# A change to a kernel

A Trainium2 kernel in Tile. Each change is traced through the code before it is run; then its result is given, and at the end why.

## The inputs

From the reference program:

~~~python
D_MODEL = 1024
BATCH = 1
SEQ = 256
DEPTH = 2
GRID_W = 64
CTX_LEN = 256
N_EVEN = (DEPTH + 1) // 2
N_ODD = DEPTH // 2
HEAD_DIM = 64
ATTN_HEADS = (D_MODEL // 2) // HEAD_DIM
ATTN_KV_HEADS = ATTN_HEADS // 4
ATTN_GROUP = ATTN_HEADS // ATTN_KV_HEADS
WINDOW = 128
ATTN_BLOCK = 128
ROPE_BASE = 10000.0
HGRN_EXPAND = 128
HGRN_WIDTH = D_MODEL // 2
HGRN_HEADS = HGRN_WIDTH // HGRN_EXPAND
HGRN_DK = HGRN_EXPAND
HGRN_DV = HGRN_EXPAND
CHUNK = 64
RET_HEADS = 4
RET_DK = D_MODEL // RET_HEADS
RET_DV = 2 * RET_DK
RET_BASE = 10000.0
FFN_HIDDEN = -(-8 * D_MODEL // (3 * 256)) * 256
A_Q = ATTN_HEADS * HEAD_DIM
A_KV = ATTN_KV_HEADS * HEAD_DIM
EVEN_PARTS = (('a_q', A_Q), ('a_k', A_KV), ('a_v', A_KV), ('b_q', HGRN_WIDTH), ('b_ff', HGRN_WIDTH),
              ('b_fb', HGRN_WIDTH), ('b_i', HGRN_WIDTH), ('b_g', HGRN_WIDTH))
EVEN_IN = A_Q + 2 * A_KV + 5 * HGRN_WIDTH
EVEN_OUT = A_Q + HGRN_HEADS * HGRN_DV
ODD_OUT = RET_HEADS * RET_DV
EPS = 1e-6
DN_HEADS = 8
def setup_inputs(seed=0):
    out = dict(first_inputs(seed))
    for name, value in second_inputs(seed + 1).items():
        if name != "x":
            out[name + "_2"] = value
    return out
def setup_inputs(seed=0):
    import zlib
    import numpy as np
    out = dict(_drawn_inputs(seed))
    spreads = {}
    factors = {'norm_g': 4.031,
     'attn_qk_norm_g': 8.0,
     'attn_sink': 8.0,
     'hgrn_out_norm_g': 8.0,
     'hgrn_lb': 8.0,
     'norm_mix_2': 4.818,
     'dn_norm_2': 7.643,
     'swa_q_norm_2': 8.0,
     'swa_k_norm_2': 8.0,
     'swa_sinks_2': 3.885,
     'norm_ffn_2': 3.041,
     'ffn_conv_b_2': 5.245}
    for name, (base, spread) in spreads.items():
        noise = np.random.default_rng([zlib.crc32(name.encode()), seed]).standard_normal(out[name].shape)
        drawn = base * np.exp(spread * noise) if base else spread * noise
        out[name] = jnp.asarray(drawn.astype(out[name].dtype))
    for name, factor in factors.items():
        out[name] = (out[name] * factor).astype(out[name].dtype)
    return out
~~~

## The kernel

This version passes the check below. Parts that the changes do not touch are left out, as marked.

~~~python
from contextlib import ExitStack, contextmanager
import numpy as np
import concourse.bass as bass
import concourse.tile as tile
from concourse import mybir
from concourse.ap import AP
from concourse._compat import with_exitstack
F32 = mybir.dt.float32
F32R = mybir.dt.float32r
I32 = mybir.dt.int32
AF = mybir.ActivationFunctionType
ALU = mybir.AluOpType
AX = mybir.AxisListType
PSUM = bass.MemoryType.PSUM
P = 128
D = 1024
NEG = -1.0e30
EPS = 1e-6
FFH = 2816
NFB = FFH // P
def _consts():
    c = {}
# ... lines 23 to 38 left out
    c["rmask"] = f(np.tile((np.arange(512) % 64 != 0)[None], (P, 1)))
# ... lines 40 to 43 left out
    for tb in range(2):
# ... lines 45 to 48 left out
    c["pinv"] = np.tile(pinv[None], (P, 1))
    groups = {"even": [k for k in c if k in ("rmask",) or k[:4] in ("acos", "asin")],
              "lev": [k for k in c if k.startswith("lev")]}
    groups["main"] = [k for k in c if not any(k in g for g in groups.values())]
    cols, arrs = {}, {}
    for g, names in groups.items():
        off = 0
        for k in names:
            cols[k] = (off, off + c[k].shape[1])
            off += c[k].shape[1]
        arrs[g] = np.ascontiguousarray(np.concatenate([c[k] for k in names], 1).astype(np.float32))
# ... lines 60 to 77 left out
_COLS, _ARRS = _consts()
def _rev(ap):
    dims = [list(d) for d in ap.ap]
    s, n = dims[-1]
    dims[-1] = [-s, n]
    return AP(ap.tensor, ap.offset + s * (n - 1), dims)
class Net:
    def __init__(self, ctx, tc, I, out):
        self.ctx, self.tc, self.nc, self.I, self.out = ctx, tc, tc.nc, I, out
        self.n = 0
        e = ctx.enter_context
        self.cp = e(tc.tile_pool(name="cp", bufs=1, reuse_waits="tile"))
        self.wp = e(tc.tile_pool(name="wp", bufs=2))
        self.st = e(tc.tile_pool(name="st", bufs=4))
        self.mpool = e(tc.tile_pool(name="mp", bufs=1, reuse_waits="tile"))
        self.gran, self.pool_every = 0, 4
    def t(self, pool, shape, dtype=F32, tag=None, bufs=None):
        self.n += 1
        kw = {} if bufs is None else {"bufs": bufs}
        return pool.tile(list(shape), dtype, tag=tag or f"u{self.n}", name=f"{tag or 'u'}_{self.n}", **kw)
    @contextmanager
    def psum(self, **banks):
        assert sum(banks.values()) == 8
        self.n += 1
        self.banks = banks
        with self.tc.tile_pool(name=f"ps{self.n}", bufs=1, space=PSUM, reuse_waits="tile") as self.ps:
            for tag in ("acc", "mod", "rc", "sm"):
                if tag in banks:
                    self.bank(tag)
            yield
    def bank(self, tag):
        if tag not in self.banks:
            tag = "acc" if tag == "mod" else "sm"
        return self.t(self.ps, [P, 512], tag=tag, bufs=self.banks[tag])
    def acc(self):
        return self.bank("acc")
    def sm(self):
        return self.bank("sm")
    def rc(self):
        return self.bank("rc")
    def sw(self):
        return self.bank("mod")
    def col(self, w=1, tag="col"):
        return self.t(self.st, [P, w], tag=f"{tag}{w}", bufs=8 if w == 1 else 3)
    def const(self, pool, group):
        a = _ARRS[group]
        ct = self.t(pool, a.shape, I32 if a.dtype == np.int32 else F32, tag=f"k_{group}", bufs=1)
        self.nc.sync.dma_start(ct, self.I[f"k_{group}"])
        return ct
    def c(self, name, group=None):
        a, b = _COLS[name]
        return (self.cmain if group is None else group)[:, a:b]
    def rsqrt(self, ss, w, scale):
        v = self.col(w, "rv")
        self.nc.gpsimd.tensor_scalar(v, ss, scale, EPS, ALU.mult, ALU.add)
        r = self.col(w, "rr")
        self.nc.gpsimd.tensor_tensor(r, v, self.neghalf[:, 0:w], ALU.pow)
        return r
    def split(self, hi, lo, src, lo_eng=None):
        self.nc.scalar.copy(hi, src)
        (lo_eng or self.nc.vector).tensor_tensor(lo, src, hi.bitcast(F32), ALU.subtract)
# ... lines 139 to 141 left out
        raw = v(self.t(self.wp, [P, 1024], tag="raw", bufs=4))
# ... lines 143 to 151 left out
    def mm3(self, out, ah, al, bh, bl, start, stop):
        mm = self.nc.tensor.matmul
        mm(out, lhsT=ah, rhs=bh, start=start, stop=False)
        mm(out, lhsT=ah, rhs=bl, start=False, stop=False)
        mm(out, lhsT=al, rhs=bh, start=False, stop=stop)
    def proj_tm(self, h, tbs, w, c0, cw, evac, rows=None, kbs=None, tail=0):
        kbs = list(range(w.shape[0] // P)) if kbs is None else list(kbs)
        per = min(len(kbs), 1024 // cw)
        outer = tail * per >= len(kbs)
        accs = {} if outer else {tb: self.acc() for tb in tbs}
        k0s = list(range(0, len(kbs), per))
        def load(k0):
            ks = kbs[k0:k0 + per]
            if rows is not None:
                srcs = rows(ks, c0, cw)
            else:
                s = w[ks[0] * P:(ks[-1] + 1) * P, c0:c0 + cw].rearrange("(k p) n -> p k n", p=P)
                srcs = [(0, P, 0, len(ks), s)]
            wh, wl = self.wload(srcs, len(ks), cw)
            return [(k, wh[:, j, :], wl[:, j, :]) for j, k in enumerate(ks)]
        def mul(tb, n, k, wh, wl):
            hh, hl = h(k)
            s = slice(n * P, n * P + P)
            self.mm3(accs[tb][:, :cw], hh[:, s], hl[:, s], wh, wl, k == kbs[0], k == kbs[-1])
        cut = len(k0s) - tail
        for k0 in k0s[:cut]:
            for kw in load(k0):
                for n, tb in enumerate(tbs):
                    mul(tb, n, *kw)
        last = [kw for k0 in k0s[cut:] for kw in load(k0)]
        for n, tb in enumerate(tbs):
            if outer:
                accs[tb] = self.acc()
            for kw in last:
                mul(tb, n, *kw)
            evac(tb, accs[tb][:, :cw])
    def proj_narrow(self, h, tbs, w, c0, cw, evac):
        for o in range(0, cw, 256):
            self.proj_tm(h, tbs, w, c0 + o, 256, lambda tb, pa, s=slice(o, o + 256): evac(tb, s, pa), tail=2)
    def wfm(self, w, c0):
        g = []
        for k0 in (0, 4):
            s = w[k0 * P:(k0 + 4) * P, c0:c0 + 256].rearrange("(k p) n -> p k n", p=P)
            g.append(self.wload([(0, P, 0, 4, s)], 4, 256))
        return lambda k: (g[k // 4][0][:, k % 4], g[k // 4][1][:, k % 4])
    def fm_block(self, h, t0, t1, wt, fb, out):
        s = slice(fb * P, fb * P + P)
        mm = self.nc.tensor.matmul
        for k in range(8):
            wh, wl = wt(k)
            hh, hl = h(k)
            mm(out, lhsT=wh[:, s], rhs=hh[:, t0:t1], start=k == 0, stop=False)
            mm(out, lhsT=wh[:, s], rhs=hl[:, t0:t1], start=False, stop=False)
            mm(out, lhsT=wl[:, s], rhs=hh[:, t0:t1], start=False, stop=k == 7)
    def fm_pair(self, h, T, w, c0):
        wt = self.wfm(w, c0)
        for f0 in range(0, 2, 512 // T):
            pa = self.acc().rearrange("p (f t) -> p f t", t=T)
            for f in range(512 // T):
                self.fm_block(h, 0, T, wt, f0 + f, pa[:, f])
            yield slice(f0, f0 + 512 // T), pa
    def setup(self):
        nc, I = self.nc, self.I
        self.cmain = self.const(self.cp, "main")
        self.ident = self.c("ident")
        self.neghalf = self.t(self.cp, [P, 40], tag="neghalf")
        nc.gpsimd.memset(self.neghalf, -0.5)
        self.half = self.t(self.cp, [P, 16], tag="half")
        nc.gpsimd.memset(self.half, 0.5)
        self.ones2 = self.t(self.cp, [P, 2], tag="ones2")
        nc.gpsimd.memset(self.ones2, 1.0)
        rows = self.t(self.wp, [P, 1024], tag="raw", bufs=4)[:96, :P]
        r8 = lambda a: a.rearrange("(k p) -> k p", p=P)
        self.vidx = {}
        at = 0
        def put(key, ap):
            nonlocal at
            n = ap.shape[0]
            nc.sync.dma_start(rows[at:at + n], ap)
            self.vidx[key] = at
            at += n
        put("c", I["c"].rearrange("o (k p) -> (o k) p", p=P))
        put("cc", r8(I["c_ctx"]))
        put("c2", I["c_2"].rearrange("o (k p) -> (o k) p", p=P))
        put("ng", I["norm_g"].rearrange("l s (k p) -> (l s k) p", p=P))
        put("nm", I["norm_mix_2"].rearrange("l (k p) -> (l k) p", p=P))
        put("nf", I["norm_ffn_2"].rearrange("l (k p) -> (l k) p", p=P))
        put("lb", I["hgrn_lb"].rearrange("l (k p) -> (l k) p", p=P))
        pt = self.sm()
        nc.tensor.transpose(pt[:, :at], rows[:at], self.ident[:at, :at])
        self.vc = self.t(self.cp, [P, 96], tag="vcols")
        nc.vector.tensor_copy(self.vc[:, :at], pt[:, :at])
        self.ones = self.t(self.cp, [P, 32], tag="ones")
        nc.gpsimd.memset(self.ones, 1.0)
        sil = self.sil = self.t(self.cp, [P, 24], tag="sil")
        nc.scalar.activation(sil, self.vc[:, 0:24], AF.Silu)
        self.cond = []
        for keys in ((0, 8), (16,)):
            s = self.t(self.cp, [P, 8, 32], tag=f"cond{len(self.cond)}")
            nc.gpsimd.memset(s, 0.0)
            for m, o in enumerate(keys):
                nc.vector.tensor_copy(s[:, :, m], sil[:, o:o + 8])
            self.cond.append(s)
    def vcol(self, key, i, n=8):
        a = self.vidx[key] + i * n
        return self.vc[:, a:a + n]
    def mods(self, w, bias, cond, nm):
        self.n += 1
        cols = self.t(self.mpool, [P, 2, 48], tag="modcols", bufs=4)
        dram = self.tc.dram_tile([nm, 6 * D], F32, name=f"moddram{self.n}")
        return {"w": w, "bias": bias, "cond": cond, "nm": nm, "cols": cols, "dram": dram}
    def mod_round(self, M, r, big=False):
        nc = self.nc
        w, cond = M["w"], M["cond"]
        pa = self.bank("mod")
        gw = 2 if big else 1
        for k in range(8):
            for g in range(0, 4, gw):
                raw = self.t(self.wp, [P, 1024], tag="raw", bufs=4) if big else self.t(self.mpool, [P, 512], tag="mraw", bufs=3)
                c0 = r * 2048 + g * 512
                nc.sync.dma_start(raw, w[k * P:k * P + P, c0:c0 + gw * 512])
                for q in range(gw):
                    nc.tensor.matmul(pa[32 * (g + q):32 * (g + q) + 32], lhsT=cond[:, k, :], rhs=raw[:, q * 512:q * 512 + 512],
                                     start=k == 0, stop=k == 7)
        self.mod_cols(M, r, pa, range(M["nm"]))
    def mod_sums(self, M, r, pool, v):
        nc = self.nc
        pa = self.bank("mod")
        for g in range(4):
            acc = self.t(pool, [P, 512], tag="macc", bufs=2)
            for k in range(8):
                raw = self.t(self.mpool, [P, 512], tag="mraw", bufs=3)
                c0 = r * 2048 + g * 512
                nc.sync.dma_start(raw, M["w"][k * P:k * P + P, c0:c0 + 512])
                if k:
                    nc.vector.scalar_tensor_tensor(acc, raw, v[:, k:k + 1], acc, ALU.mult, ALU.add)
                else:
                    nc.scalar.activation(acc, raw, AF.Copy, scale=v[:, 0:1])
            nc.tensor.matmul(pa[32 * g:32 * g + 32], lhsT=self.ones, rhs=acc, start=True, stop=True)
        self.mod_cols(M, r, pa, range(1))
    def mod_cols(self, M, r, pa, ms):
        nc = self.nc
        bias, cols, dram = M["bias"], M["cols"], M["dram"]
        row = self.t(self.mpool, [P, 512], tag="modrow", bufs=1)
        nc.gpsimd.memset(row, 0.0)
        for m in ms:
            src = bias[r * 2048:r * 2048 + 2048].rearrange("(g n) -> g n", n=512)
            nc.sync.dma_start(self.quads(row, m), src)
        nc.vector.tensor_tensor(row, pa, row, ALU.add)
        if r > 0:
            for m in ms:
                nc.sync.dma_start(dram[m, r * 2048:r * 2048 + 2048].rearrange("(g n) -> g n", n=512), self.quads(row, m))
        pt = self.bank("mod")
        for j in range(4):
            nc.tensor.transpose(pt[:, j * P:j * P + P], row[:, j * P:j * P + P], self.ident)
        v = pt.rearrange("p (j g q) -> p g j q", j=4, q=32)
        for m in ms:
            nc.vector.tensor_copy(cols[:, m, r * 16:r * 16 + 16].rearrange("p (g j) -> p g j", g=4), v[:, :, :, m])
    def quads(self, row, m):
        return row.rearrange("(g q) n -> g q n", q=32)[:, m]
    def modpair(self, cols, m, shift, scale, gain):
        a = self.t(self.mpool, [P, 8], tag="moda", bufs=4)
        self.nc.vector.scalar_tensor_tensor(a, cols[:, m, scale * 8:scale * 8 + 8], 1.0, gain, ALU.add, ALU.mult)
        return a, cols[:, m, shift * 8:shift * 8 + 8]
    def gate(self, pool, dram, m, sec, bufs=1):
        gt = self.t(pool, [P, D], tag="gate", bufs=bufs)
        self.nc.sync.dma_start(gt, dram[m, sec * D:sec * D + D].unsqueeze(0).to_broadcast([P, D]))
        return gt
    def square(self, x, pool, bufs=2):
        junk = self.t(pool, [P, x.shape[-1]], tag="xs", bufs=bufs)
        ss = self.col()
        self.nc.scalar.activation(junk, x, AF.Square, scale=float(D ** -0.5), accum_out=ss)
        return ss
    def norm_fm_rows(self, x, pool, bank="sm", part=EPS):
        nc = self.nc
        if isinstance(x, tuple):
            src, x = x[0], self.t(pool, [P, D], tag="xin", bufs=4)
            nc.sync.dma_start(x, src)
        ss = self.square(x if part is EPS else x[:, 512:], pool)
        rs = self.col(1, "rs")
        nc.gpsimd.tensor_scalar(ss, ss, part, None, ALU.add)
        nc.gpsimd.tensor_tensor(rs, ss, self.neghalf[:, 0:1], ALU.pow)
        diag = self.t(pool, [P, P], tag="diag", bufs=2)
        nc.vector.tensor_scalar(diag, self.ident, rs, None, ALU.mult)
        pts = []
        for half in range(2):
            pt = self.bank(bank)
            for j in range(4):
                k = half * 4 + j
                nc.tensor.matmul(pt[:, j * P:j * P + P], lhsT=x[:, k * P:k * P + P], rhs=diag, start=True, stop=True)
            pts.append(pt)
        return pts
    def norm_fm_cols(self, pts, ab, h, t0, pool):
        nc = self.nc
        a, b = ab
        hh, hl = h
        for half, pt in enumerate(pts):
            hf = self.t(pool, [P, 4, P], tag="hf", bufs=2)
            for j in range(4):
                k = half * 4 + j
                if j % 2:
                    nc.scalar.activation(hf[:, j], pt[:, j * P:j * P + P], AF.Identity, bias=b[:, k:k + 1], scale=a[:, k:k + 1])
                else:
                    nc.vector.tensor_scalar(hf[:, j], pt[:, j * P:j * P + P], a[:, k:k + 1], b[:, k:k + 1], ALU.mult, ALU.add)
# ... lines 356 to 359 left out
        def make(c0, last=False):
            def evac(tb, pa):
                w = pa.shape[-1]
                tmp = self.t(pool, [P, 512], tag="res", bufs=2)[:, :w]
                g = gt[tb // 2 * 2]
                nc.vector.tensor_tensor(tmp, pa, g[:, c0:c0 + w], ALU.mult)
                xc = x[tb][:, c0:c0 + w]
                (nc.vector if last and c0 else nc.gpsimd).tensor_tensor(xc, xc, tmp, ALU.add)
                if last:
                    (self.norm if c0 else self.norm_half)(tb)
            return evac
        return make
    def out_proj(self, h, tbs, w, x, gt, pool, rows=None, kbs=None):
        ev = self.residual(x, gt, pool)
        for c0 in (0, 512):
            self.proj_tm(h, tbs, w, c0, 512, ev(c0, True), rows=rows, kbs=kbs, tail=c0 // 128)
    def fm_tiles(self):
        hi, lo = self.hT
        return (hi, lo), lambda k: (hi[:, k], lo[:, k])
    def open_h(self, pool, T):
        self.T = T
        self.hT = tuple(self.t(pool, [P, 8, T], F32R, tag=nm) for nm in ("hTh", "hTl"))
    def scratch(self, x, ab):
        self.n += 1
        self.nx, self.nab, self.nss = x, ab(), {}
        self.ns = ExitStack()
        self.npool = self.ns.enter_context(self.tc.tile_pool(name=f"nm{self.n}", bufs=1, side="right", reuse_waits="tile"))
    def ffn(self, h, tbs, w_in, w_out, x, gt, follow, conv=None):
        nc, tc = self.nc, self.tc
        T = len(tbs) * P
        if follow:
            self.scratch(*follow)
        with tc.tile_pool(name=f"ff{self.n}", bufs=1, reuse_waits="tile") as pool:
            nb = 6 if T == 512 else 11
            gt = gt(pool)
            groups = [range(0, 6), range(6, 11)] if T == 512 else [range(0, 11)]
            for js in groups:
                hid = {}
                for j in js:
                    hi = self.t(pool, [P, 2, T], F32R, tag="hidh", bufs=nb)
                    lo = self.t(pool, [P, 2, T], F32R, tag="hidl", bufs=nb)
                    hid[j] = (hi, lo)
                    act = self.t(pool, [P, 2, T], tag="act", bufs=2)
                    c = (w_in, j * 256, FFH + j * 256)
                    for part, f, t, pa in self.first_pair(h, tbs, *c, pool, conv) if j == 0 else self.pairs(h, T, *c):
                        a = act[:, f, t]
                        if part == 1:
                            nc.vector.tensor_tensor(a, pa, a, ALU.mult)
                            self.split(hi[:, f, t], lo[:, f, t], a)
                        elif conv is None:
                            nc.scalar.activation(a, pa, AF.Silu)
                        else:
                            cv, cb = conv
                            for n, blk in enumerate(range(2 * j, 2 * j + 2)):
                                nc.vector.tensor_scalar(a[:, n], pa[:, n], cv[:, 2, blk:blk + 1], cb[:, blk:blk + 1], ALU.mult, ALU.add)
                                for s, tap in ((1, 1), (2, 0)):
                                    nc.vector.scalar_tensor_tensor(a[:, n, s:], pa[:, n, :T - s], cv[:, tap, blk:blk + 1], a[:, n, s:], ALU.mult, ALU.add)
                            nc.scalar.activation(a, a, AF.Silu)
                ev = self.residual(x, gt, pool)
                kbs = [2 * j + fb for j in js for fb in range(2)]
                for c0 in (0, 512):
                    end = js[-1] == 10
                    self.proj_tm(lambda k: (hid[k // 2][0][:, k % 2], hid[k // 2][1][:, k % 2]), tbs, w_out, c0, 512,
                                 ev(c0, end and follow is not None), kbs=kbs, tail=4 if end and c0 else 0)
    def pairs(self, h, T, w, *cols):
        for i, c0 in enumerate(cols):
            for fb, pa in self.fm_pair(h, T, w, c0):
                yield i, fb, slice(0, T), pa
    def first_pair(self, h, tbs, w, c0, c1, pool, together):
        nc = self.nc
        T = len(tbs) * P
        banks = [self.rc().rearrange("p (f t) -> p f t", t=T) for _ in range(2)] if together else None
        got = []
        def rows(ks, _, cw):
            return [(0, P, 0, len(ks), w[ks[0] * P:(ks[-1] + 1) * P, c:c + 256].rearrange("(k p) n -> p k n", p=P), slice(i * 256, i * 256 + 256))
                    for i, c in enumerate((c0, c1))]
        def evac(tb, pa):
            raw = self.t(pool, [P, 512], tag="res", bufs=2)
            nc.scalar.copy(raw, pa)
            t = slice(tb * P, tb * P + P)
            pt = None if together else self.sm().rearrange("p (i f t) -> p i f t", i=2, f=2)
            for i in range(2):
                for f in range(2):
                    nc.tensor.transpose(banks[i][:, f, t] if together else pt[:, i, f], raw[:, (2 * i + f) * P:(2 * i + f) * P + P], self.ident)
            got.append((t, pt))
        self.proj_tm(h, tbs, w, 0, 512, evac, rows=rows, tail=4)
        for t, pt in [(slice(0, T), banks)] if together else got:
            for i in range(2):
                yield i, slice(0, 2), t, pt[i] if together else pt[:, i]
    def bcast_rows(self, pool, ap, w, tag):
        r = self.t(pool, [P, w], tag=tag, bufs=1)
        self.nc.sync.dma_start(r, ap.unsqueeze(0).to_broadcast([P, w]))
        return r
    def softmax_rows(self, S, p, nmx, rs, scale, negsink):
        nc = self.nc
        nc.vector.tensor_reduce(nmx, S, AX.X, ALU.max, negate=True)
        nc.vector.tensor_scalar(nmx, nmx, scale, negsink, ALU.mult, ALU.min)
        nc.scalar.activation(p, S, AF.Exp, bias=nmx, scale=scale, accum_out=rs)
    def even(self, h, M, load, follow):
        nc, tc, I = self.nc, self.tc, self.I
        w = I["even_w_in"][0]
        TBS = [0, 1, 2, 3]
        AQ, AK, BQ, BFF, BFB, BI, BG = 0, 512, 768, 1280, 1792, 2304, 2816
        pool = lambda nm, **kw: tc.tile_pool(name=nm, bufs=1, reuse_waits="tile", **kw)
# ... lines 464 to 482 left out
            def gates_in(pair):
                for nm, c0 in (("ff", BFF), ("fb", BFB), ("q", BQ)):
                    st = src[nm, pair] = half(nm)
                    wt = self.wfm(w, c0 + pair * 256)
                    for fb in range(2):
                        pa = self.acc()
                        self.fm_block(h, 0, 512, wt, fb, pa)
                        nc.scalar.activation(st[fb], pa, AF.Copy, scale=0.5 if nm == "q" else 1.0)
# ... lines 491 to 497 left out
                    def ev_kv(tb, c, pa):
                        nc.scalar.copy(raw[tb][:, 512:], pa[:, :P])
                        nc.scalar.copy(av[:, tb], pa[:, P:])
# ... lines 501 to 532 left out
                def ev_g(tb, c, pa):
                    g = gs[tb][:, c]
                    nc.scalar.activation(g, pa, AF.Tanh, scale=0.5)
                    nc.vector.scalar_tensor_tensor(g, g, 1.0, pa, ALU.add, ALU.mult)
                    g2 = g.rearrange("p (h d) -> p h d", d=P)
                    nc.gpsimd.tensor_tensor(g2, g2, gain.unsqueeze(1).to_broadcast([P, 2, P]), ALU.mult)
# ... lines 539 to 551 left out
    def even_out(self, y, M, x, follow):
        nc, tc, I = self.nc, self.tc, self.I
        wo = I["even_w_out"][0]
        def rows(ks, c0, cw):
            r = []
            for i, k in enumerate(ks):
                if k < 4:
                    r.append((0, 64, i, i + 1, wo[k * 64:k * 64 + 64, c0:c0 + cw].unsqueeze(1)))
                    r.append((64, P, i, i + 1, wo[256 + k * 64:256 + k * 64 + 64, c0:c0 + cw].unsqueeze(1)))
                else:
                    r.append((0, P, i, i + 1, wo[k * P:k * P + P, c0:c0 + cw].unsqueeze(1)))
            return r
        self.scratch(x, follow)
        with tc.tile_pool(name="evo", bufs=1, reuse_waits="tile") as rp:
            gates = {2 * m: self.gate(rp, M["dram"], m, 2, 2) for m in range(2)}
            self.out_proj(y, [0, 1, 2, 3], wo, x, gates, rp, rows=rows)
    def hgrn_head(self, hp, ke, imask, hd, raw, lo2, hi2, v):
# ... lines 569 to 573 left out
        T = lambda: self.t(hp, [P, 512], tag="T", bufs=3)
        A = [self.t(hp, [P, 512], tag=f"A{d}{hd % 2}") for d in range(2)]
# ... lines 576 to 587 left out
        for d, kk in enumerate(sig):
            C = T() if d else C0
# ... lines 590 to 599 left out
            E = T()
# ... lines 601 to 615 left out
        for d in range(2):
            S = self.rc()
# ... lines 618 to 646 left out
        for n0 in (0, 4):
            U = [self.rc() for _ in range(2)]
# ... lines 649 to 667 left out
        for tb in range(4):
# ... lines 669 to 682 left out
        rs = self.rsqrt(ss, 4, 1.0 / P)
        nc.vector.tensor_tensor(tb3(sig[1]), tb3(o), rs.unsqueeze(2).to_broadcast([P, 4, P]), ALU.mult)
        yield
    def even_prep(self, ap, ke, raw, qT, kT):
        nc, I = self.nc, self.I
        gain = self.t(ap, [P, 10, 64], tag="qkg")
# ... lines 689 to 691 left out
        for tb in (2, 3, 0, 1):
# ... lines 693 to 730 left out
    def even_attention(self, ap, qT, kT, av, tbs):
        nc, tc, I = self.nc, self.tc, self.I
# ... lines 733 to 737 left out
        def scores(tb, g0, kv):
# ... lines 739 to 742 left out
            for g in range(2):
                S = self.sm()[:, :nk]
# ... lines 745 to 774 left out
        before = None
        for u in [(tb, g0, kv) for tb in tbs for g0 in (0, 2) for kv in range(2)]:
# ... lines 777 to 779 left out
            before = now
            yield
        output(*before)
    def load_x(self, pool, src, tag):
        r = []
        for tb in range(2):
            xt = self.t(pool, [P, D], tag=f"{tag}{tb}")
            self.nc.sync.dma_start(xt, src[tb * P:tb * P + P])
            r.append(xt)
        return r
    def norm_half(self, tb):
        if tb < len(self.nx):
            ss = self.square(self.nx[tb][:, :512], self.npool)
            self.nc.gpsimd.tensor_scalar(ss, ss, EPS, None, ALU.add)
            self.nss[tb] = ss
    def norm(self, tb):
        if tb < len(self.nx):
            pts = self.norm_fm_rows(self.nx[tb], self.npool, part=self.nss[tb])
            self.norm_fm_cols(pts, self.nab[tb // 2], self.hT, tb * P, self.npool)
    def normed(self):
        self.ns.close()
        return self.fm_tiles()[1]
    def layer_even(self, M, load):
        I = self.I
        TBS = [0, 1, 2, 3]
        cols = M["cols"]
        src = [I[nm][0, tb * P:tb * P + P] for nm in ("x", "ctx") for tb in range(2)]
        self.scratch([(a,) for a in src], lambda: None)
        pts = [self.norm_fm_rows(a, self.npool, banks) for a, banks in zip(self.nx, ("acc", "rc", "sm", "sm"))]
        self.mod_round(M, 0, big=True)
        ab = [self.modpair(cols, m, 0, 1, self.vcol("ng", 0)) for m in range(2)]
        for tb in TBS:
            self.norm_fm_cols(pts[tb], ab[tb // 2], self.hT, tb * P, self.npool)
        return lambda: self.even(self.normed(), M, load, lambda: [self.modpair(cols, m, 3, 4, self.vcol("ng", 1)) for m in range(2)])
    def even_ffn(self, x, M, M1, M2, M3, mp):
        I = self.I
        TBS = [0, 1, 2, 3]
        h = self.normed()
        self.mod_round(M1, 0)
        with self.tc.high_priority(-3000):
            for m, rs in ((M1, (1, 2)), (M2, (0, 1, 2)), (M3, (0, 1, 2))):
                for r in rs:
                    self.mod_sums(m, r, mp, self.sil[:, 0:8] if m is M1 else self.sil[:, 16:24])
        self.ffn(h, TBS, I["ffn_w_in"][0], I["ffn_w_out"][0], x, lambda p: {tb: self.gate(p, M["dram"], tb // 2, 5, 2) for tb in (0, 2)},
                 (x, lambda: [self.modpair(M1["cols"], m, 0, 1, self.vcol("ng", 2)) for m in range(2)]))
    def odd(self, h, x, M):
        nc, tc, I = self.nc, self.tc, self.I
        w, wo = I["odd_w_in"][0], I["odd_w_out"][0]
        TBS = [0, 1, 2, 3]
        with tc.tile_pool(name="od", bufs=1, reuse_waits="tile") as op:
            rope = self.const(op, "rope")
            co, si = rope[:, 0:256], rope[:, 256:512]
            for hp2 in range(2):
                yh = self.t(op, [P, 8, 256], F32R, tag="oyh", bufs=1)
                yl = self.t(op, [P, 8, 256], F32R, tag="oyl", bufs=1)
                for hd in (2 * hp2, 2 * hp2 + 1):
                    dec = self.t(op, [P, 4, 256], tag="dec", bufs=2)
                    nc.sync.dma_start(dec, I["k_dec"][:, hd * 1024:hd * 1024 + 1024].rearrange("p (s t) -> p s t", s=4))
                    v = self.t(op, [P, 4, 512], tag="ov", bufs=2)
                    self.proj_tm(h, TBS, w, 2048 + hd * 512, 512, lambda tb, pa: nc.scalar.copy(v[:, tb], pa), tail=0 if hd else 4)
                    fm = {}
                    for nm, c0, T in (("q", 0, 256), ("k", 1024, 512)):
                        wt = self.wfm(w, c0 + hd * 256)
                        tl = self.t(op, [P, 2, T], tag=f"o{nm}", bufs=2)
                        pas = []
                        for fb in range(2):
                            pa = self.acc()
                            self.fm_block(h, 0, T, wt, fb, pa[:, :T])
                            pas.append(pa)
                        if T == 512:
                            for fb in range(2):
# ... lines 851 to 866 left out
                    for s2 in range(2):
                        S = self.sm()
# ... lines 869 to 875 left out
                    for tb in range(2):
# ... lines 877 to 881 left out
                        nc.scalar.activation(y, o, AF.Square, accum_out=ss)
                        rs = self.rsqrt(ss, 1, 1.0 / 512)
                        nc.vector.scalar_tensor_tensor(y, o, rs, gs[:, tb], ALU.mult, ALU.mult)
                        py = self.sm()
                        for j in range(4):
# ... lines 887 to 889 left out
                if hp2 == 0:
                    gate = self.gate(op, M["dram"], 0, 2)
                else:
                    self.scratch(x[:2], lambda: [self.modpair(M["cols"], 0, 3, 4, self.vcol("ng", 3))])
                ev = self.residual(x, {0: gate}, op)
                for c0 in (0, 512):
                    self.proj_tm(lambda k, a=yh, b=yl: (a[:, k], b[:, k]), [0, 1], wo[hp2 * 1024:hp2 * 1024 + 1024], c0, 512, ev(c0, hp2 > 0),
                                 tail=hp2 * c0 // 128)
    def layer_odd(self, x, M, M1, done, room):
        I = self.I
        h = self.normed()
        done()
        self.odd(h, x, M)
        h = self.normed()
        self.setup2(room("c2"))
        self.open_h(room("h2"), 256)
        self.ffn(h, [0, 1], I["ffn_w_in"][1], I["ffn_w_out"][1], x, lambda p: {0: self.gate(p, M["dram"], 0, 5)},
                 (x[:2], lambda: [self.modpair(M1["cols"], 0, 0, 1, self.vcol("nm", 0))]))
    def setup2(self, cp):
        nc, I = self.nc, self.I
# ... lines 910 to 915 left out
        for i, nm in enumerate(("m_gt", "m_le")):
            nc.vector.tensor_copy(self.swmask[:, i * P:i * P + P], self.c(nm))
        with self.tc.tile_pool(name="s2", bufs=1, reuse_waits="tile") as sp:
# ... lines 919 to 961 left out
    def mixer2(self, h, x, M, l):
        nc, tc, I = self.nc, self.tc, self.I
        w = I["w_in_2"][l]
        TBS = [0, 1]
        Z, AB, SQ, SK, GA, GB = 3072, 4096, 4112, 5136, 5392, 6416
        pool = lambda name, **kw: tc.tile_pool(name=name, bufs=1, reuse_waits="tile", **kw)
        def gates(dst, c0):
            for hf in range(2):
                s = slice(hf * 512, hf * 512 + 512)
                self.proj_tm(h, TBS, w, c0 + hf * 512, 512, lambda tb, pa, s=s: nc.scalar.activation(dst[tb][:, s], pa, AF.Tanh, scale=0.5))
# ... lines 972 to 976 left out
                def ev_k(tb, pa):
                    nc.scalar.copy(sraw[tb][:, 1024:], pa[:, :256])
                    nc.vector.tensor_copy(dn.abr[:, tb], pa[:, 256:])
                def kab(ks, c0, cw):
                    r = lambda a, n: w[ks[0] * P:(ks[-1] + 1) * P, a:a + n].rearrange("(k p) n -> p k n", p=P)
                    return [(0, P, 0, len(ks), r(SK, 256), slice(0, 256)), (0, P, 0, len(ks), r(AB, 16), slice(256, 272))]
# ... lines 983 to 1017 left out
                def ev_z(tb, pa, hf=hf):
                    g = gz[tb][:, hf * 512:hf * 512 + 512].rearrange("p (h d) -> p h d", d=P)
                    pz = pa.rearrange("p (h d) -> p h d", d=P)
                    nc.scalar.activation(g, pz, AF.Tanh, scale=0.5)
                    nc.vector.scalar_tensor_tensor(g, g, 1.0, pz, ALU.add, ALU.mult)
                    nc.gpsimd.tensor_tensor(g, g, gain.unsqueeze(1).to_broadcast([P, 4, P]), ALU.mult)
# ... lines 1024 to 1039 left out
                        def ev_b(tb, pa, hf=hf):
                            c = yb[tb][:, hf * 512:hf * 512 + 512]
                            nc.vector.scalar_tensor_tensor(c, c, 1.0, pa, ALU.add, ALU.mult)
# ... lines 1043 to 1047 left out
                def ev_a(tb, pa, hf=hf):
                    c = yb[tb][:, hf * 512:hf * 512 + 512]
                    a = ga[tb][:, hf * 512:hf * 512 + 512]
                    nc.vector.scalar_tensor_tensor(a, a, 1.0, pa, ALU.add, ALU.mult)
                    nc.gpsimd.tensor_tensor(a, a, c, ALU.add)
                    pt = self.sm()
                    for j in range(4):
                        nc.tensor.transpose(pt[:, j * P:j * P + P], a[:, j * P:j * P + P], self.ident)
                    s = slice(tb * P, tb * P + P)
                    self.split(mh[:, hf * 4:hf * 4 + 4, s], ml[:, hf * 4:hf * 4 + 4, s], pt.rearrange("p (j t) -> p j t", t=P))
# ... lines 1058 to 1064 left out
        nc, I = self.nc, self.I
# ... lines 1066 to 1074 left out
        for tb in range(2):
# ... lines 1076 to 1106 left out
    def swa(self, ap, sraw, heads, out):
# ... lines 1108 to 1110 left out
        def queries(tb, kv):
            qh, ql = (self.t(ap, [P, 4, P], F32R, tag=nm, bufs=2) for nm in ("sqh", "sql"))
            pq = self.sm()
            for j in range(4):
                h0 = (kv * 8 + 2 * j) * 64
                nc.tensor.transpose(pq[:, j * P:j * P + P], sraw[tb][:, h0:h0 + P], self.ident)
            self.split(qh, ql, pq.rearrange("p (h t) -> p h t", t=P))
            return qh, ql
        def scores(tb, kv, gg, qh, ql):
# ... lines 1120 to 1125 left out
            for g0 in range(0, 4, per):
                S = self.sm()
                mask = (self.swmask[:, 256 - nk:] if tb else self.swmask[:, P:]).unsqueeze(1).to_broadcast([P, per, nk])
                nc.tensor.matmul(S, lhsT=self.identr, rhs=mask, start=True, stop=False)
                for j in range(per):
                    for i, (q, k) in enumerate(((qh, kTh), (qh, kTl), (ql, kTh))):
                        nc.tensor.matmul(S[:, j * nk:j * nk + nk], lhsT=q[r, g0 + j], rhs=k[r, kv, 0:nk],
                                         start=False, stop=j == per - 1 and i == 2)
# ... lines 1134 to 1138 left out
                for j in range(per):
                    g = g0 + j
                    nc.scalar.activation(Pm[:, g], S3[:, j], AF.Exp, bias=nmx[:, g:g + 1], scale=qso[:, g:g + 1], accum_out=rsum[:, g:g + 1])
            nc.vector.tensor_tensor(es, so, nmx, ALU.add)
            nc.scalar.activation(es, es, AF.Exp)
# ... lines 1144 to 1160 left out
        before = None
        for tb in range(2):
            for kv in range(2):
                q = queries(tb, kv)
                for gg in range(2):
# ... lines 1166 to 1168 left out
                    before = now
                    yield
        output(*before)
    def layer2(self, x, l, M, M1):
        I, cols = self.I, M["cols"]
        self.mixer2(self.normed(), x, M, l)
        h = self.normed()
        fcv = self.convs[l][1]
        self.ffn(h, [0, 1], I["w_up_2"][l], I["w_down_2"][l], x, lambda p: {0: self.gate(p, M["dram"], 0, 5)},
                 M1 and (x, lambda: [self.modpair(M1["cols"], 0, 0, 1, self.vcol("nm", l + 1))]), conv=(fcv[:, 0:3], fcv[:, 3]))
    def run(self):
        tc, nc, I = self.tc, self.nc, self.I
        with ExitStack() as right:
            pool = lambda st, name: st.enter_context(tc.tile_pool(name=name, bufs=1, side="right", reuse_waits="tile"))
            cx, h1 = ExitStack(), ExitStack()
            with self.psum(acc=2, sm=3, rc=2, mod=1):
                self.setup()
                M = [self.mods(I["mod_w"][l], I["mod_b"][l], self.cond[0], 2) for l in range(2)]
                M += [self.mods(I["w_ada_2"][l], I["b_ada_2"][l], self.cond[1], 1) for l in range(2)]
                self.open_h(h1.enter_context(tc.tile_pool(name="h1", bufs=1, reuse_waits="tile")), 512)
                even = self.layer_even(M[0], lambda: self.load_x(pool(right, "xp"), I["x"][0], "x") + self.load_x(pool(cx, "cx"), I["ctx"][0], "c"))
                even = even()
                x = next(even)
            with self.psum(acc=4, sm=3, mod=1), h1, cx:
                next(even, None)
                with tc.tile_pool(name="ma", bufs=1, reuse_waits="tile") as mp:
                    self.even_ffn(x, *M, mp)
                    self.layer_odd(x, M[1], M[2], cx.close, lambda nm: pool(right, nm))
            with self.psum(acc=3, sm=2, rc=2, mod=1):
                self.layer2(x[:2], 0, M[2], M[3])
                self.layer2(x[:2], 1, M[3], None)
                for tb in range(2):
                    nc.sync.dma_start(self.out[0, tb * P:tb * P + P], x[tb])
class Delta:
    def __init__(self, net, pool, h, w, l):
        self.net, self.nc, self.op, self.h, self.w, self.l = net, net.nc, pool, h, w, l
        net.n += 1
        self.ldram = net.tc.dram_tile([P, 1024], F32, name=f"ldram{net.n}")
        self.tdram = [net.tc.dram_tile([P, 256], F32, name=f"tdram{net.n}_{i}") for i in range(2)]
        self.cols8 = {nm: net.t(pool, [P, 2, 8], tag=f"d{nm}")
                      for nm in ("beta", "g", "gc", "neg", "k1", "kss", "ke", "tj", "sq", "kp", "qe")}
        self.gl = net.t(pool, [P, 8, 2, 2], tag="dgl")
        self.abr = net.t(pool, [P, 2, 16], tag="abr")
        self.kf, self.kT, self.wT, self.q = ([net.t(pool, [P, 4, P], tag=f"{nm}{pr}") for pr in range(4)] for nm in ("kf", "kT", "wT", "q"))
        self.W, self.LT, self.R = ([net.t(pool, [P, 4, 64], tag=f"{nm}{pr}") for pr in range(4)] for nm in ("W", "LT", "R"))
    def B(self, tag, bufs=2, pool=None):
        return self.net.t(pool or self.op, [P, 4, P], tag=tag, bufs=bufs)
    def pr8(self, nm, pr):
        return self.cols8[nm][:, :, 2 * pr:2 * pr + 2].rearrange("p t h -> p h t")
    @staticmethod
    def u3(a):
        return a.rearrange("p (u t) -> p u t", t=P)
    @staticmethod
    def uc(a):
        return a[:, :256].rearrange("p (u t) -> p u t", t=64)
    def chunks(self, out, l, r):
        for u in range(4):
            for c in range(2):
                s = slice(c * 64, c * 64 + 64)
                self.nc.tensor.matmul(out[s, u * 64:u * 64 + 64], lhsT=l(u, s), rhs=r(u, s), start=True, stop=True)
        return self.uc(out)
    @staticmethod
    def u4(a):
        return a.rearrange("p (h b) t -> p h b t", b=2)
    def wide(self, nm, pr, n=P):
        return self.pr8(nm, pr).unsqueeze(3).to_broadcast([P, 2, 2, n])
    def gates(self):
        net, nc, I, l = self.net, self.nc, self.net.I, self.l
# ... lines 1237 to 1239 left out
        wide = lambda v: v.unsqueeze(1).to_broadcast([P, 2, 8])
        nc.scalar.activation(beta, self.abr[:, :, 8:], AF.Tanh, scale=0.5)
        nc.vector.tensor_scalar(beta, beta, 0.5, 0.5, ALU.mult, ALU.add)
        nc.vector.tensor_tensor(a, self.abr[:, :, :8], wide(db), ALU.add)
        nc.scalar.activation(e, a, AF.Abs)
        nc.scalar.activation(e, e, AF.Exp, scale=-1.0)
# ... lines 1246 to 1252 left out
        for i, nm in enumerate(("tri", "blk")):
            for tb in range(2):
                nc.tensor.matmul(pg[:, i * 16 + tb * 8:i * 16 + tb * 8 + 8], lhsT=net.c(nm), rhs=g[:, tb], start=True, stop=True)
        for tb in range(2):
# ... lines 1257 to 1268 left out
        dcv, _ = net.convs[self.l]
        for _, pa in net.fm_pair(self.h, 256, self.w, c0 + pair * 256):
# ... lines 1271 to 1279 left out
    def row_sums(self, pr, G):
        for u in range(4):
            hd, tb = 2 * pr + u // 2, u % 2
            self.nc.tensor.matmul(G[:, u * P:u * P + P], lhsT=self.cols8["g"][:, tb, hd:hd + 1].to_broadcast([P, P]),
                                  rhs=self.net.c("tri"), start=True, stop=True)
        return self.u3(G)
    def keys(self, pr):
# ... lines 1287 to 1303 left out
        G = self.chunks(net.rc(), lambda u, s: self.cols8["g"][s, hd(u)[0], hd(u)[1]:hd(u)[1] + 1].to_broadcast([64, 64]), lambda u, s: net.c("trc")[s])
# ... lines 1305 to 1337 left out
    def levels(self, vp, prs):
        net, nc, u3, u4 = self.net, self.nc, self.u3, self.u4
        R, LT = self.R, self.LT
# ... lines 1341 to 1356 left out
        for pr in prs:
            F = self.full[pr % 2]
# ... lines 1359 to 1380 left out
    def values(self, pr):
        net, nc, u3, u4 = self.net, self.nc, self.u3, self.u4
        vf = self.B("tmp")
        self.conv_silu(2048, pr, vf, nc.vector)
        vp = net.sm()
        for u in range(4):
            nc.tensor.transpose(vp[:, u * P:u * P + P], vf[:, u], net.ident)
        nc.vector.tensor_tensor(u4(self.kf[pr]), u4(u3(vp)), self.wide("sq", pr), ALU.mult)
# ... lines 1389 to 1391 left out
        for tb in range(2):
# ... lines 1393 to 1435 left out
    def turn(self, ys):
        net, nc = self.net, self.nc
        hi, lo = ([net.t(self.op, [P, 2, 2, P], F32R, tag=f"{nm}{pr}") for pr in range(4)] for nm in ("kT", "q"))
        for tb, g, y in ys:
            py = net.sm()
            for i in range(4):
                nc.tensor.transpose(py[:, i * P:i * P + P], y[:, i], net.ident)
            for j in range(2):
                v = py[:, j * 256:j * 256 + 256].rearrange("p (h t) -> p h t", t=P)
                net.split(hi[2 * g + j][:, :, tb], lo[2 * g + j][:, :, tb], v)
        flat = lambda a, i: a[:, i].rearrange("p b t -> p (b t)")
        return lambda k: (flat(hi[k // 2], k % 2), flat(lo[k // 2], k % 2))
@with_exitstack
def tile_net(ctx: ExitStack, tc: tile.TileContext, ins, out: bass.AP):
    Net(ctx, tc, ins, out).run()
_INS = ["x", "c", "ctx", "c_ctx", "mod_w", "mod_b", "norm_g", "ffn_w_in", "ffn_w_out", "even_w_in", "even_w_out",
# ... lines 1452 to 1455 left out
def kernel(**inputs):
# ... lines 1457 to 1464 left out
    for key, a in arrays.items():
        ins[key[3:-5]] = nc.dram_tensor(key, a.shape, mybir.dt.from_np(a.dtype), kind="ExternalInput").ap()
    out = nc.dram_tensor("out_0_dram", (1, 256, D), F32, kind="ExternalOutput").ap()
# ... lines 1468 to 1472 left out
~~~

## The check

Each version is built for the chip and then run in the instruction-level simulator with its race detector on. The run must end, and the outputs must be finite and agree with the reference within bounds. A version can fail by a data race, a semaphore race, a deadlock, NaN or inf, wrong values, a read of memory that it has not written, or a refusal by the build. The simulator fills memory that was never written with NaN and refuses most reads of bytes that still belong to an earlier tile. Tile gives a tile its slot at its first write; tiles of one tag take their slots in the order in which the code first writes them, while other ready work may be reordered; a deadlock over slots is found when the kernel is built.

## Change 1, to the kernel above

~~~diff
--- before.py
+++ after.py
@@ -1,4 +1,5 @@
 from contextlib import ExitStack, contextmanager
+from itertools import chain
 import numpy as np
 import concourse.bass as bass
 import concourse.tile as tile
@@ -241,17 +242,20 @@
         nc.tensor.transpose(pt[:, :at], rows[:at], self.ident[:at, :at])
         self.vc = self.t(self.cp, [P, 96], tag="vcols")
         nc.vector.tensor_copy(self.vc[:, :at], pt[:, :at])
-        self.ones = self.t(self.cp, [P, 32], tag="ones")
-        nc.gpsimd.memset(self.ones, 1.0)
-        sil = self.sil = self.t(self.cp, [P, 24], tag="sil")
+        self.ones = self.t(self.cp, [P, 2, 32], tag="ones")
+        nc.gpsimd.memset(self.ones, 0.0)
+        for m in range(2):
+            nc.gpsimd.memset(self.ones[:, m, m:m + 1], 1.0)
+        sil = self.t(self.cp, [P, 24], tag="sil")
         nc.scalar.activation(sil, self.vc[:, 0:24], AF.Silu)
-        self.cond = []
+        self.cond, self.vs = [], []
         for keys in ((0, 8), (16,)):
             s = self.t(self.cp, [P, 8, 32], tag=f"cond{len(self.cond)}")
             nc.gpsimd.memset(s, 0.0)
             for m, o in enumerate(keys):
                 nc.vector.tensor_copy(s[:, :, m], sil[:, o:o + 8])
             self.cond.append(s)
+            self.vs.append([sil[:, o:o + 8] for o in keys])
     def vcol(self, key, i, n=8):
         a = self.vidx[key] + i * n
         return self.vc[:, a:a + n]
@@ -259,7 +263,7 @@
         self.n += 1
         cols = self.t(self.mpool, [P, 2, 48], tag="modcols", bufs=4)
         dram = self.tc.dram_tile([nm, 6 * D], F32, name=f"moddram{self.n}")
-        return {"w": w, "bias": bias, "cond": cond, "nm": nm, "cols": cols, "dram": dram}
+        return {"w": w, "bias": bias, "cond": self.cond[cond], "vs": self.vs[cond], "nm": nm, "cols": cols, "dram": dram}
     def mod_round(self, M, r, big=False):
         nc = self.nc
         w, cond = M["w"], M["cond"]
@@ -274,21 +278,29 @@
                     nc.tensor.matmul(pa[32 * (g + q):32 * (g + q) + 32], lhsT=cond[:, k, :], rhs=raw[:, q * 512:q * 512 + 512],
                                      start=k == 0, stop=k == 7)
         self.mod_cols(M, r, pa, range(M["nm"]))
-    def mod_sums(self, M, r, pool, v):
+    def mod_sums(self, M, r, pool):
         nc = self.nc
         pa = self.bank("mod")
+        vs = M["vs"][:M["nm"] if r == 0 else 1]
         for g in range(4):
-            acc = self.t(pool, [P, 512], tag="macc", bufs=2)
+            accs = [self.t(pool, [P, 512], tag=f"macc{m}", bufs=2 - m) for m in range(len(vs))]
             for k in range(8):
                 raw = self.t(self.mpool, [P, 512], tag="mraw", bufs=3)
                 c0 = r * 2048 + g * 512
                 nc.sync.dma_start(raw, M["w"][k * P:k * P + P, c0:c0 + 512])
-                if k:
-                    nc.vector.scalar_tensor_tensor(acc, raw, v[:, k:k + 1], acc, ALU.mult, ALU.add)
-                else:
-                    nc.scalar.activation(acc, raw, AF.Copy, scale=v[:, 0:1])
-            nc.tensor.matmul(pa[32 * g:32 * g + 32], lhsT=self.ones, rhs=acc, start=True, stop=True)
-        self.mod_cols(M, r, pa, range(1))
+                for v, acc in zip(vs, accs):
+                    if k:
+                        nc.vector.scalar_tensor_tensor(acc, raw, v[:, k:k + 1], acc, ALU.mult, ALU.add)
+                    else:
+                        nc.scalar.activation(acc, raw, AF.Copy, scale=v[:, 0:1])
+            for m, acc in enumerate(accs):
+                nc.tensor.matmul(pa[32 * g:32 * g + 32], lhsT=self.ones[:, m], rhs=acc, start=m == 0, stop=m == len(accs) - 1)
+            if g == 3:
+                self.mod_cols(M, r, pa, range(len(vs)))
+            yield
+    def fill(self, n):
+        for _ in range(n):
+            next(self.todo, None)
     def mod_cols(self, M, r, pa, ms):
         nc = self.nc
         bias, cols, dram = M["bias"], M["cols"], M["dram"]
@@ -399,6 +411,7 @@
                     hi = self.t(pool, [P, 2, T], F32R, tag="hidh", bufs=nb)
                     lo = self.t(pool, [P, 2, T], F32R, tag="hidl", bufs=nb)
                     hid[j] = (hi, lo)
+                    self.fill(2 if T == 512 else 1)
                     act = self.t(pool, [P, 2, T], tag="act", bufs=2)
                     c = (w_in, j * 256, FFH + j * 256)
                     for part, f, t, pa in self.first_pair(h, tbs, *c, pool, conv) if j == 0 else self.pairs(h, T, *c):
@@ -815,11 +828,7 @@
         I = self.I
         TBS = [0, 1, 2, 3]
         h = self.normed()
-        self.mod_round(M1, 0)
-        with self.tc.high_priority(-3000):
-            for m, rs in ((M1, (1, 2)), (M2, (0, 1, 2)), (M3, (0, 1, 2))):
-                for r in rs:
-                    self.mod_sums(m, r, mp, self.sil[:, 0:8] if m is M1 else self.sil[:, 16:24])
+        self.todo = chain.from_iterable(self.mod_sums(m, r, mp) for m, rs in ((M1, (0, 1, 2)), (M2, (0, 1, 2)), (M3, (0, 1, 2))) for r in rs)
         self.ffn(h, TBS, I["ffn_w_in"][0], I["ffn_w_out"][0], x, lambda p: {tb: self.gate(p, M["dram"], tb // 2, 5, 2) for tb in (0, 2)},
                  (x, lambda: [self.modpair(M1["cols"], m, 0, 1, self.vcol("ng", 2)) for m in range(2)]))
     def odd(self, h, x, M):
@@ -837,6 +846,7 @@
                     nc.sync.dma_start(dec, I["k_dec"][:, hd * 1024:hd * 1024 + 1024].rearrange("p (s t) -> p s t", s=4))
                     v = self.t(op, [P, 4, 512], tag="ov", bufs=2)
                     self.proj_tm(h, TBS, w, 2048 + hd * 512, 512, lambda tb, pa: nc.scalar.copy(v[:, tb], pa), tail=0 if hd else 4)
+                    self.fill(2)
                     fm = {}
                     for nm, c0, T in (("q", 0, 256), ("k", 1024, 512)):
                         wt = self.wfm(w, c0 + hd * 256)
@@ -1183,8 +1193,8 @@
             cx, h1 = ExitStack(), ExitStack()
             with self.psum(acc=2, sm=3, rc=2, mod=1):
                 self.setup()
-                M = [self.mods(I["mod_w"][l], I["mod_b"][l], self.cond[0], 2) for l in range(2)]
-                M += [self.mods(I["w_ada_2"][l], I["b_ada_2"][l], self.cond[1], 1) for l in range(2)]
+                M = [self.mods(I["mod_w"][l], I["mod_b"][l], 0, 2) for l in range(2)]
+                M += [self.mods(I["w_ada_2"][l], I["b_ada_2"][l], 1, 1) for l in range(2)]
                 self.open_h(h1.enter_context(tc.tile_pool(name="h1", bufs=1, reuse_waits="tile")), 512)
                 even = self.layer_even(M[0], lambda: self.load_x(pool(right, "xp"), I["x"][0], "x") + self.load_x(pool(cx, "cx"), I["ctx"][0], "c"))
                 even = even()
~~~

### Trace

1. The diff, in order.
   - Import of `chain`.
   - `setup`: `ones` becomes [P, 2, 32], zero except column m of row m; `sil` is no longer kept on self; `self.vs` holds slices of `sil`.
   - `mods`: takes an index into `cond` and `vs`.
   - `mod_sums`: becomes a generator with tiles `macc0` (bufs 2) and `macc1` (bufs 1), PSUM tag `mod`, matmuls accumulating over m, and one yield per g.
   - `fill(n)`: advances `self.todo`.
   - `ffn`: `self.fill(2 if T == 512 else 1)` per j, after the `hidh`/`hidl` tiles.
   - `even_ffn`: `self.mod_round(M1, 0)` and the eager loop are removed; `self.todo` is built lazily with M1 round 0 included.
   - `odd`: `self.fill(2)` per head.
   - `run`: passes 0 and 1 to `mods`.

2. `ones`. `memset(self.ones, 0.0)` comes first, then `self.ones[:, m, m:m + 1]` gets 1.0 for m = 0 and 1. As lhsT, `self.ones[:, m]` is [P, 32] with column m all ones. The product's row m is the column sum of acc and its other 31 rows are 0. For g = 2, m = 1, output partition 65 gets the sum for the second condition. `quads(row, m)` picks partition 32g + m, which is 65. The layout agrees with `mod_cols`.

3. Accumulation flags. With two accs, m = 0 has start True, stop False, and m = 1 has start False, stop True, on the same partitions 32g to 32g+31 and the same bank. The Trainium skill's PSUM page states that a starting matmul clears has-written bits only over the bank and the quadrants it writes, so g = 1 leaves quadrant 0 alone. Row 0 becomes s0 + 0 and row 1 becomes 0 + s1. With one acc, start and stop are both True. The arithmetic is sound.

4. `vs`. `self.vs` is [[sil 0:8, sil 8:16], [sil 16:24]]. M[0] and M[1] have nm 2; M[2] and M[3] have nm 1. `vs = M["vs"][:M["nm"] if r == 0 else 1]` gives 2 for M1 round 0 and 1 otherwise. The old call used 0:8 for M1 and 16:24 for the rest, so these match. `sil` is written by the Silu activation in `setup`, well before.

5. Space. `macc` at 2 × 2048 bytes becomes `macc0` 2 × 2048 plus `macc1` 2048, a growth of 2 KiB per partition, and `ones` grows by 128 bytes. The full total cannot be formed because pools are partly left out.

6. Does the todo list finish in time? M1, M2 and M3 with 3 rounds and 4 yields each make 36 steps. Fills: `even_ffn` has 11 values of j times 2, making 22; `odd` has 4 heads times 2, making 30; the ffn in `layer_odd` adds 11, making 41. All 36 run before the third psum context opens, and `next(self.todo, None)` later returns None harmlessly. No `pa` outlives its PSUM pool: the last step is in `layer_odd`, inside the `acc=4, sm=3, mod=1` context.

7. Can the held `mod` bank deadlock? `pa` is taken at g = 0 and kept across fills while `ffn` and `odd` code is interleaved. The printed code there takes `acc` and `sm`. The printed users of `mod` are `mod_round`, `mod_sums` and `mod_cols`. In `mod_cols` the `pt` bank follows the last read of `pa` in `tensor_tensor(row, pa, row, ALU.add)`, so the slot frees. No cycle appears.

8. Each reader of the modulation columns, now that the writers moved.
   - `odd`'s gate reads section 2 of M[1], which round 1 stores at step 8 of 22: written.
   - `modpair(M["cols"], 0, 3, 4, ...)` in `odd` reads columns 24 to 39, from rounds 1 and 2, done at step 12: written.
   - The `ffn` in `layer_odd` reads M[2] columns 0 to 15, done at step 16 of 30: written.
   - The follow of `layer2` reads M[3], done by step 28: written.

9. The remaining reader is the follow of the first ffn: `lambda: [self.modpair(M1["cols"], m, 0, 1, self.vcol("ng", 2)) for m in range(2)]`. When is that lambda run? `ffn` begins with `if follow: self.scratch(*follow)`, and `scratch` executes `self.nx, self.nab, self.nss = x, ab(), {}`. So `ab()` is called at the head of `ffn`, before the pool `ff`, before the j loop and before any `self.fill`.

10. What it reads: `scalar_tensor_tensor(a, cols[:, m, 8:16], 1.0, gain, ...)` for m = 0 and 1, where cols is M[1]'s `modcols` tile. The returned shift is the slice `cols[:, m, 0:8]`, read later.

11. Who has written `cols` of M[1] by then? `mods` only makes the tile. `mod_round(M[0], 0)` in `layer_even` writes M[0]'s own tile. `even` is partly left out, but its parameter M is M[0] and M[1] is not passed to it. The old code had `self.mod_round(M1, 0)` just before `ffn`, whose `mod_cols` wrote columns 0 to 15 for both m. That call is gone, and the generator object does nothing until first advanced. The first write of columns 0:16 comes from the 4th step, at j = 1's second advance.

12. Could Tile move the write ahead of the read? Dependencies follow the order in which the code issues instructions, so the later `tensor_copy` into `cols` is a write after the read and is held behind it. The `modcols` tile gets its slot at its first write, so at the `modpair` read it has none and holds no data. Priority cannot help, because the write is held behind the read. This holds on every schedule.

13. Form of the failure. The first bad access is a VectorE read of 8 columns of a tile that nothing has written. It would give NaN if let through, reaching `moda` and then layer 1's normalised input, but the read of unwritten memory comes before any output effect.

14. Weighing: arithmetic, flags, step counts and bank use hold. The certain fault is step 9's early `ab()`, which reads M[1]'s columns before the lazy round 0 writes them. The forecast is a failure by a read of never-written memory, with NaN as its later symptom only.

Verdict before the run: it reads memory that it has not written, or goes out of bounds (chance of passing: 3 in 100).

### Result

The version read memory that it had not written, or went out of bounds.

~~~text
RuntimeError: Attempt to read data for sbuf tensor modcols_20_111 (id: 17) accessed memory that's uninitialized
~~~

## Trying a fix

Steps 9 to 11 found this fault: `modcols_20_111` fits M[1]'s `cols`, read by `ab()` in `scratch` before any `fill`. The repair must put that read after step 4 of `todo`; evaluating in `norm` does so without pulling round 0 ahead of `ffn`.

~~~diff
--- before.py
+++ after.py
@@ -394,5 +394,5 @@
     def scratch(self, x, ab):
         self.n += 1
-        self.nx, self.nab, self.nss = x, ab(), {}
+        self.nx, self.nab, self.nss = x, ab, {}
         self.ns = ExitStack()
         self.npool = self.ns.enter_context(self.tc.tile_pool(name=f"nm{self.n}", bufs=1, side="right", reuse_waits="tile"))
@@ -808,4 +808,6 @@
     def norm(self, tb):
         if tb < len(self.nx):
+            if callable(self.nab):
+                self.nab = self.nab()
             pts = self.norm_fm_rows(self.nx[tb], self.npool, part=self.nss[tb])
             self.norm_fm_cols(pts, self.nab[tb // 2], self.hT, tb * P, self.npool)
~~~

The first `norm` of that `ffn` runs in an evacuation of the second group's last projection, after 22 steps, so columns 0 to 15 of both conditions are written. The lambda runs once per `scratch`; `layer_even` never needs its None. No tile is added, and `moda` keeps four slots with later first writes. The remaining risk is a left-out direct use of `nab`, or a fault in the interleaved sums that the first error hid; both look small. Chance of passing: 87 in 100.

The patched version passed the check.

The pass confirms that the read now follows its writer, at 22 advances instead of none. The patch cures the fault and keeps round 0 inside `ffn`, with `self.fill(2)` in `odd` as the change had it; it was not run on a chip. It gives up only the early issue of the `modpair` operations, which now come within an evacuation. `self.fill(4)` before `self.ffn` in `even_ffn` would be another place, not run.

## Why change 1 failed

A read waits only for writes that the code issues before it, and a generator issues nothing until it is advanced; a later write is held behind the read. In the passing kernel `self.mod_round(M1, 0)`, just before `ffn`, protected the read.

A chip would be harmed too: the gain tile `moda` would be computed from whatever bytes were there. The shift slice is read later, after its write.

The trace in hindsight. The forecast was right, by the real cause; steps 9 to 11 decided it. Step 7 is incomplete in "The printed users of `mod` are `mod_round`, `mod_sums` and `mod_cols`": `psum` also calls `self.bank(tag)` for it, and `sw` returns `self.bank("mod")`, though no printed line calls `sw`. Its "No cycle appears" rested partly on left-out lines of `odd`; the pass of the patched version settles that for its order. Step 12's claim that the tile has no slot at the read is not borne out by the message, which names the tile and says only that its memory was uninitialized; the forecast does not need it.

The recounts hold: 36 steps, 22, 30 and 41 advances, first column write at the fourth. Steps 8 and 9 are incomplete in "Each reader of the modulation columns" and "The remaining reader": they list `odd`'s gate but omit, among others, the section 5 gates, `self.gate(p, M["dram"], 0, 5)`, in `layer_odd` and `layer2`. Those are harmless, since M[1]'s round 2 ends at step 12 and all 36 steps precede `layer2`. No second fault showed.

To carry over. When eager work becomes a generator, find each reader's call time, including lambdas invoked inside a helper such as `scratch`, and check that enough advances precede it in code order.
